# A change to a kernel

A Trainium2 kernel in raw Bass. Each change is traced through the code before it is run; then its result is given, and at the end why.

## The inputs

From the reference program:

~~~python
D_MODEL = 1024
BATCH = 1
SEQ = 1024
DEPTH = 1
DEC_BATCH = 8
DEC_SEQ = 8
PAST_LEN = 2048
PAGE_SIZE = 128
D_ATTN = D_MODEL // 2
D_CONV = D_MODEL - D_ATTN
HEAD_DIM = 64
N_HEADS = D_ATTN // HEAD_DIM
N_KV_HEADS = 2
KV_DIM = N_KV_HEADS * HEAD_DIM
WINDOW = 128
BLOCK = 128
CONV_WIDTH = 31
CONV_GROUPS = 8
MEM_LEN = 256
MEM_HEADS = 4
MEM_HEAD_DIM = D_MODEL // MEM_HEADS
N_GROUPS = 4
EXPERTS_PER_GROUP = 8
N_EXPERTS = N_GROUPS * EXPERTS_PER_GROUP
TOP_K = 2
D_EXPERT = D_MODEL // 4
D_IN = D_ATTN + 2 * KV_DIM + 2 * D_CONV
EPS = 1e-6
NEG_INF = -1e30
kernel_name = 'hymba_swa_conformer_hmoe_step'
~~~

The reference program's inputs, by name, type and shape:

~~~text
x_prompt: float32 [1, 1024, 1024]
x_sample: float32 [8, 8, 1024]
cache_swa_k: float32 [1, 8, 128, 2, 64]
cache_swa_v: float32 [1, 8, 128, 2, 64]
state_conv: float32 [1, 8, 30, 512]
cache_mem_k: float32 [1, 8, 256, 4, 256]
cache_mem_v: float32 [1, 8, 256, 4, 256]
mem_prompt: float32 [1, 256, 1024]
norm_mix_g: float32 [1, 1024]
w_in: float32 [1, 1024, 1792]
q_norm_g: float32 [1, 64]
k_norm_g: float32 [1, 64]
attn_sinks: float32 [1, 8]
conv_dw_w: float32 [1, 31, 512]
conv_dw_b: float32 [1, 512]
conv_ln_g: float32 [1, 512]
conv_ln_b: float32 [1, 512]
w_out: float32 [1, 1024, 1024]
norm_xa_g: float32 [1, 1024]
norm_mem_g: float32 [1, 1024]
w_mq: float32 [1, 1024, 1024]
w_mk: float32 [1, 1024, 1024]
w_mv: float32 [1, 1024, 1024]
mq_norm_g: float32 [1, 256]
mk_norm_g: float32 [1, 256]
w_mo: float32 [1, 1024, 1024]
norm_ffn_g: float32 [1, 1024]
w_router_group: float32 [1, 1024, 4]
b_router_group: float32 [1, 4]
w_router_expert: float32 [1, 1024, 32]
b_router_expert: float32 [1, 32]
w_exp_gate: float32 [1, 32, 1024, 256]
w_exp_up: float32 [1, 32, 1024, 256]
w_exp_down: float32 [1, 32, 256, 1024]
~~~

## The kernel

This version passes the check below. Parts that the changes do not touch are left out, as marked.

~~~python
import numpy as np
import concourse.bass as bass
from concourse import mybir
from contextlib import ExitStack
D = 1024
DC = D // 128
SEQ, DEC_B, DEC_T = 1024, 8, 8
NS = DEC_B * DEC_T
NTOK = SEQ + NS
HEADS, HD, KVH = 8, 64, 2
CONV, TAPS = 512, 31
CC = CONV // 128
# ... lines 13 to 15 left out
NG, EPG = 4, 8
NE, FE = 32, 256
NT = 9
PART = 32
NR = 24
OVER = 28
NSLOT = NR + OVER
NB = NR
EVEN = (NB + 1) // 2
POS = 256
SORT_TILE = 5
SLOTS, YBUFS = 6, 3
PAD_TOK = 4096.0
OVER_AT = 7
DVE_TAPS = 23
# ... lines 31 to 33 left out
CAPS = ((7, 5, 4, 4, 4, 3, 3, 3), (4, 3, 3, 3, 3, 3, 2, 2), (4, 3, 3, 3, 2, 2, 2, 2), (4, 3, 2, 2, 2, 2, 2, 2))
def rank_of(g, j):
    return EPG * g + j
COLUMNS = [((3, 4, 0, 2), (2, 5, 0, 2)), ((2, 6, 0, 2), (3, 6, 0, 2)), ((1, 7, 0, 2), (3, 2, 0, 2)), ((3, 5, 0, 2), (0, 0, 0, 2)),
# ... lines 38 to 42 left out
BLOCKS = [0, 20, 1, 21, 22, 15, 11, 16, 2, 7, 3, 13, 14, 12, 23, 8, 4, 9, 19, 17, 18, 5, 10, 6]
FIRST = [rank_of(*b[0][0:2]) for b in COLUMNS]
SECOND = [rank_of(*b[1][0:2]) for b in COLUMNS if len(b) == 2]
FAR = [rank_of(0, 0), rank_of(0, 1)]
# ... lines 47 to 57 stand in the diff
    CAT[_n] = (_at, _at + _w)
    _at += _w
NCONST = _at
def shape_constants():
    c = np.zeros((128, NCONST), np.float32)
    p = np.arange(128)
    def put(name, v):
        c[:v.shape[0], CAT[name][0]:CAT[name][1]] = v
# ... lines 66 to 79 left out
            rows.append(-slope[:, None] / SCALE * dist)
    put("dist_s", np.concatenate(rows + [(j[:, None] == np.arange(4)[None, :]) * 1.0], 1))
# ... lines 82 to 87 stand in the diff
    for s in range(1, NT):
        tok[:, s] = (s - 1) * 128 + p - PAD_TOK
    put("tok", tok)
    put("thr", np.tile(128.0 * np.arange(8)[None, :], (128, 1)))
    put("sel", np.tile(np.array(FIRST + SECOND + FAR, np.float32)[None, :], (128, 1)))
    put("caps", np.tile(32.0 * np.array(CAPS, np.float32).reshape(1, NE), (128, 1)))
    put("o16", np.tile(np.arange(OVER)[None, :], (128, 1)))
# ... lines 95 to 97 left out
def weight_plan():
    need, uses = [], {}
    for n, at in enumerate(BLOCKS):
# ... lines 101 to 103 left out
    slot, count, landed, freed = {}, [0] * SLOTS, {}, {}
# ... lines 105 to 119 left out
def build(nc, i, o):
    f32 = mybir.dt.float32
    i32 = mybir.dt.int32
# ... lines 123 to 126 left out
    with ctx:
# ... lines 128 to 131 left out
        W = sb("W", 38912)
        RIN, ROUT, RMQ, RMO = 0, 14336, 22528, 30720
        G = sb("G", 12800)
        cst = sb("cst", 256)
        ident, meanw = cst[:, 0:128], cst[:, 128:256]
        cvec = sb("cvec", 48)
# ... lines 138 to 143 left out
        LG = sb("LG", NT * 36)
        WR = sb("WR", DC * 36)
        gate_1 = sb("gate_1", 1)
        idxs = sb("idxs", 4, i32)
        samp_i = sb("samp_i", NSLOT, i32)
# ... lines 149 to 154 stand in the diff
        def view(base, off, *dims):
            n = int(np.prod(dims))
            v = base[:, off:off + n]
            if len(dims) == 2:
                return v.rearrange("p (a b) -> p a b", a=dims[0])
            if len(dims) == 3:
                return v.rearrange("p (a b c) -> p a b c", a=dims[0], b=dims[1])
            if len(dims) == 4:
                return v.rearrange("p (a b c d) -> p a b c d", a=dims[0], b=dims[1], c=dims[2])
            return v
# ... lines 165 to 175 left out
        def XB(s):
            return XR[(s + 3) % 4]
# ... lines 178 to 184 left out
        S = view(W, RMO, HEADS, 256)
# ... lines 186 to 215 left out
        Z3 = view(W, ROUT + 3072, D)
        H3 = view(W, ROUT + 4096, DC, 128)
# ... lines 218 to 223 left out
        S2S = view(W, ROUT, 2, MEM)
        OS = view(W, ROUT + 512, 2, MHD)
        PTP = view(W, ROUT + 3072, 4, 4, 128)
        DIAG = view(W, RIN + 8192, TAPS - DVE_TAPS, CC, 128)
        RC_AT = ROUT + 8136 - (NCONST - CAT["tri"][0])
        RC = W[:, RC_AT:ROUT + 8136]
# ... lines 230 to 236 stand in the diff
            v = view(W, _t[0], *dims)
            _t[0] += int(np.prod(dims))
            return v
        down8, T_TOP, T_KEY, T_OG, T_SEL, T_O = tt(8), tt(4), tt(EPG), tt(NG), tt(EPG), tt(2, EPG)
        RO, RP3, RM, RR, RQ, TABLE = tt(2, NE), tt(2, NE), tt(NE), tt(2, POS), tt(2, 2, NE), view(G, 12288, POS)
        T_EXP, T_GATE, T_FLAG, T_SAMP, T_TOK = tt(NG), tt(3), tt(NR), tt(NR), tt(NR)
        CNT, KEY, GCNT, GRANK, RANK, PERM, PSEL, OWN = tt(NE), tt(NE), tt(NG), tt(NG), tt(NE), tt(NE), tt(NSEL + 2), tt(1)
# ... lines 244 to 259 left out
        RRO, RQO = view(G, 9216, 2 * NT, 128), view(G, 11520, 2 * NT, 2, OVER)
        LT, PAIR = view(G, 12544, 128), view(G, 12672, 36)
        gate_s = dwT[:, 0:NSLOT]
        SLOT = [(0, 4096), (6144, 10240), (RMQ, RMQ + 4096), (RMO, RMO + 4096)]
        WGU = [view(W, a, 2, DC, FE) for a, _ in SLOT]
        WGU.append(view(W, RMQ, 2, 8192)[:, :, 6144:8192].rearrange("p g (c f) -> p g c f", c=DC))
# ... lines 266 to 272 stand in the diff
        AT = [view(W, ROUT + 7168 + 256 * r, 2, 128) for r in range(2)]
        B = [ctx.enter_context(nc.psum_tensor(f"bank{k}", [128, 512], f32)) for k in range(8)]
        x1_d = nc.dram_tensor("x1_scratch", [NTOK, D], f32).ap()
        z3_d = nc.dram_tensor("z3_scratch", [NTOK, D], f32).ap()
# ... lines 277 to 287 left out
        V_MEM, V_MIX, V_XA, V_DWB, V_LNG, V_LNB, V_GQ, V_MQ, V_FFN = 0, 8, 16, 24, 28, 32, 36, 37, 39
# ... lines 289 to 291 left out
        M = {n: sem(n) for n in """c_in memg_in small_in bc_in win_in wout_in wmq_in wmo_in dist_in wr_in skv_in rconst_in
# ... lines 293 to 295 left out
            pq_done pub_done qn_ready kn_ready v_ready kvu_out
            ub_sig u_ready qT_done uT_done kT_done qT_ready uT_ready kT_ready
            skt_done skt_ready qp2_zero qp2_ready sst_done sst_ready
            sc_done s_ready nm_ready s_exp p_ready ptA_done ptD_done ptA_ready ptD_ready pvA_done pvD_done otA_ready ot2D_ready
            conv_tap halo ln1_done xc_ready ln_sq ln_diag ln3_done ln2_done lnr_ready ln_rs v_act ln_sig ct_ready wo_done x1_ready
# ... lines 301 to 307 stand in the diff
            "q2_sq": ("mk_sq", 4),
# ... lines 309 to 333 left out
            "mkbA_ready": ("skt_ready", 2),
# ... lines 335 to 342 stand in the diff
            "over_atr": ("at_ready", NB),
            "over_dn": ("dn_done", 2 * NB),
            "over_yA": ("yb_readyA", NB),
            "over_yD": ("yb_readyD", NB),
# ... lines 347 to 381 left out
        wgu_in, zg_in, added = ring("wgu_in", SLOTS), ring("zg_in", 2), ring("added", YBUFS)
# ... lines 383 to 397 left out
        def expert_rows(name, e, c):
            rows = i[name][0, e] if isinstance(e, int) else i[name][0, bass.ds(e, 1)].rearrange("o a b -> (o a) b")
            return rows.rearrange("(p c) n -> p c n", c=c)
        def load_gate_up(eng, e, u):
            eng.dma_start(WGU[u][:, 0], expert_rows("w_exp_gate", e, DC)).then_inc(wgu_in[u], 16)
            eng.dma_start(WGU[u][:, 1], expert_rows("w_exp_up", e, DC)).then_inc(wgu_in[u], 16)
        def load_down(eng, e, u):
# ... lines 405 to 410 stand in the diff
            return dst, src
# ... lines 412 to 420 left out
        def _(sp):
# ... lines 422 to 431 left out
            for name, n in (("norm_mix_g", 8), ("norm_xa_g", 8),
                            ("conv_dw_b", 4), ("conv_ln_g", 4), ("conv_ln_b", 4)):
                sp.dma_start(STAGE[r:r + n, :], i[name][0].rearrange("(c p) -> c p", p=128)).then_inc(M["small_in"], 16)
                r += n
            for half in range(2):
# ... lines 437 to 443 stand in the diff
            for c in range(4):
                sp.dma_start(w_mv[:, 2 * c:2 * c + 2, :], wv[:, 2 * c:2 * c + 2, :]).then_inc(wmv_in[c // 2], 16)
            for s in range(2):
# ... lines 447 to 454 stand in the diff
            for g in range(2):
# ... lines 456 to 471 left out
            for it in range(NT + 2):
# ... lines 473 to 487 left out
                if s1 == 0:
                    sp.wait_ge(M["kn_ready"], 1)
                    sp.wait_ge(M["v_ready"], 1)
                    sp.wait_ge(M["u_ready"], 1)
# ... lines 492 to 496 left out
                if s1 == NT - 1:
                    sp.wait_ge(M["kn_ready"], NT)
                    sp.wait_ge(M["v_ready"], NT)
                    sp.wait_ge(M["u_ready"], NT)
# ... lines 501 to 512 left out
                if 5 <= s3 <= 7:
                    s = s3 - 5
                    sp.wait_ge(x1_out[(s + 3) % 4], 32)
                    sp.dma_start(XB(s)[0:rows_of(s), :], tok_rows(x1_d, s)).then_inc(x1_in[s], 16)
# ... lines 517 to 524 left out
            for it in range(NT + 2):
                s1, s2, s3 = it, it - 1, it - 2
                if it == 0:
                    sp.dma_start(RC, kc[:, CAT["tri"][0]:NCONST]).then_inc(M["rconst_in"], 16)
                if s3 >= 0:
                    sp.wait_ge(M["z3_ready"], AFTER["z3_ready"] + s3 + 1)
                    if s3 <= 4:
                        sp.wait_ge(x2_out[s3 % 4], 16 * (s3 // 4 + 1))
                    sp.dma_start(tok_rows(z3_d, s3), Z3[0:rows_of(s3), :]).then_inc(M["z3_out"], 16)
                if 3 <= it + 2 < NT:
                    if it + 2 == 3:
                        sp.wait_ge(x1_out[2], 48)
                    sp.dma_start(XB(it + 2), tok_rows(x1_d, it + 2)).then_inc(x1_in[(it + 2) % 4], 16)
                if s2 == 0:
                    for b in range(2, DEC_B):
# ... lines 540 to 546 left out
                        else:
                            sp.wait_ge(M["mkb_used"], b + 3) if b < 6 else sp.wait_ge(M["mvb_used"], b - 5)
# ... lines 549 to 554 stand in the diff
                if s1 == NT - 1:
                    sp.wait_ge(M["mvb_used"], DEC_B)
# ... lines 557 to 561 left out
            sp.wait_ge(M["mo_done"], AFTER["mo_done"] + 2 * NT)
            for u in range(3, SLOTS):
# ... lines 564 to 572 stand in the diff
                load_gate_up(sp, expert_id(w), WSLOT[w])
            for n in range(NB):
                if n + 1 < NB and FREED[n + 1]:
                    sp.wait_ge(M["gu_done"], n + 2)
                    for w in FREED[n + 1]:
                        load_gate_up(sp, expert_id(w), WSLOT[w])
                sp.wait_ge(M["dn_done"], 2 * n + 2)
# ... lines 580 to 591 left out
            sp.wait_ge(M["kvu_out"], 16 * (3 * DEC_B + 3))
            sp.wait_ge(M["mem_out"], 64)
        @block.gpsimd
        def _(pool):
# ... lines 596 to 638 left out
                    norm_x(s1 + NT + 3, rows_of(s1 + 1))
            def gather(col, landed, buf):
# ... lines 641 to 646 stand in the diff
                pool.indirect_dma_start(out=ys_flat, out_offset=bass.IndirectOffsetOnAxis(ap=at_s, axis=0), in_=buf, in_offset=None,
                                        bounds_check=NS - 1, oob_is_err=False, compute_op=ALU.add).then_inc(landed, 16)
            def add_block(n):
                at = BLOCKS[n]
                pool.wait_ge(M["yb_readyA"], n + 1)
                pool.wait_ge(M["yb_readyD"], n + 1)
                if n >= 2:
                    wait_add(pool, n - 2)
                add_rows(idx_i[:, at:at + 1], samp_i[:, at:at + 1], YB[n % YBUFS], added[n % YBUFS])
# ... lines 656 to 675 stand in the diff
                for n in range(NB - YBUFS, NB):
                    wait_add(pool, n)
                with pool.Fori(1, OVER + 1) as n:
                    pool.tensor_copy(idxs[:, 0:1], idx_i[:, bass.ds(n + (NR - 1), 1)])
                    pool.tensor_copy(idxs[:, 1:2], samp_i[:, bass.ds(n + (NR - 1), 1)])
                    pool.tensor_copy(gate_1[:, :], gate_s[:, bass.ds(n + (NR - 1), 1)]).then_inc(M["idx_copied"], 1)
                    pool.wait_ge(M["idx_copied"], n)
# ... lines 683 to 693 left out
        def _(pe):
            pe.wait_ge(M["c_in"], 16)
            pe.wait_ge(M["memg_in"], 16)
            pe.transpose(B[6][:, 0:8], STAGE[0:8, :], ident[0:8, 0:8]).then_inc(M["vec_tdone"], 1)
# ... lines 698 to 710 left out
            def product_pair(lhs, chunks, halves):
                for c in range(chunks):
                    done = [pe.matmul(bank[NS * g:NS * g + NS, 0:w.shape[1]], lhs(c), w, start=(c == 0), stop=(c == chunks - 1), skip_group_check=True)
# ... lines 714 to 725 left out
            def ln_variance(s3):
                n3 = rows_of(s3)
# ... lines 728 to 731 left out
            def turn_early(b, mt):
# ... lines 733 to 737 left out
                for half, done in enumerate(("mkb_tA", "mkb_tD")):
# ... lines 739 to 741 left out
                    mm.then_inc(M[done], 1)
            def ln_spread(s3):
                n3 = rows_of(s3)
                pe.wait_ge(M["ln_diag"], s3 + 1)
                pe.matmul(B[7][:, 256:256 + n3], meanw[0:n3, :], LND[0:n3, 0:n3], start=True, stop=True).then_inc(M["ln3_done"], 1)
            for m in range(2):
# ... lines 748 to 751 left out
                for c in range(DC):
                    if m == 0 and c % 2 == 0:
                        pe.wait_ge(wmk_in[c // 2], 16)
                    for half in range(2):
                        mm = pe.matmul(B[2 + half][:, :], HT[:, c, :], w_mk[:, c, 512 * half:512 * half + 512], start=(c == 0), stop=(c == DC - 1))
# ... lines 757 to 763 stand in the diff
                        mm = pe.transpose(B[6][:, 64 + 32 * c:64 + 32 * c + TAPS], DWS[0:TAPS, c * 128:(c + 1) * 128], ident[0:TAPS, 0:TAPS])
                    mm.then_inc(M["vec_tdone"], 1)
# ... lines 766 to 787 left out
            for it in range(NT + 2):
                s1, s2, s3 = it, it - 1, it - 2
                if s1 < NT:
# ... lines 791 to 794 left out
                    if s1:
                        pe.wait_ge(M["u_ready"], s1)
                    turn_z(s1 + 2, n1, (5, 4) if s1 else (1, 0))
                if s1 == NT:
                    pe.wait_ge(M["ptA_ready"], copies_before(s1 - 1))
                    pe.wait_ge(M["ptD_ready"], s1 - 1)
                    pe.wait_ge(M["u_ready"], s1)
                    turn_z(NT + 2, NS, (5, 4))
                if 0 <= s2 < NT:
# ... lines 804 to 811 left out
                    pe.transpose(B[3][:, 256:256 + n2], KN[0:n2, :], ident[0:n2, 0:n2]).then_inc(M["kT_done"], 1)
# ... lines 813 to 815 left out
                    pe.wait_ge(M["u_ready"], s2 + 1)
# ... lines 817 to 824 left out
                    if s2 == 0:
                        for b in range(DEC_B):
                            rows, at = slice(32 * (b % 4), 32 * (b % 4) + 32), 256 * (b // 4)
# ... lines 828 to 834 left out
                    else:
                        for j in range(4):
                            for kt in ([0] if s2 >= 2 else []) + [1]:
                                for kv in range(KVH):
                                    part = slice(64 * kv, 64 * kv + 64)
                                    at = 256 * (j % 2) + 128 * kt
# ... lines 841 to 843 left out
                if 0 <= s3:
                    n3 = rows_of(s3)
# ... lines 846 to 913 left out
                if 0 <= s2 < NT:
# ... lines 915 to 922 left out
                    for k, kt in enumerate(kts):
# ... lines 924 to 927 left out
                        bank = B[2 if s2 == NT - 1 else 4] if k else B[0]
# ... lines 929 to 981 left out
            def turn_memory(b):
                pe.wait_ge(mk_in[b % 2], 16 * (b // 2 + 1))
                for mt in range(2):
                    for half, (got, done) in enumerate((("mkbA_ready", "mkb_tA"), ("mkbD_ready", "mkb_tD"))):
# ... lines 986 to 989 left out
                        bank = B[(4 if mt == 0 else 0) + half]
# ... lines 991 to 1001 left out
            def table_part(bank, c, n4):
                for k in range(2):
                    lo = 64 * c + NE * k
# ... lines 1005 to 1018 left out
            def router(s3):
                n3 = rows_of(s3)
                wr = view(WR, 0, DC, 36)
                pe.wait_ge(M["wr_in"], 32)
                for c in range(DC):
                    if c % 4 == 0:
                        pe.wait_ge(M["h3_ready"], AFTER["h3_ready"] + 2 * s3 + c // 4 + 1)
                    lo = 64 * (c % 2)
                    mm = pe.matmul(B[1][lo:lo + 36, 0:n3], wr[:, c, :], H3[:, c, 0:n3], start=(c < 2), stop=(c >= DC - 2), skip_group_check=True)
                mm.then_inc(M["rt_done"], 1)
            def router_turn(s3):
                n3 = rows_of(s3)
# ... lines 1031 to 1043 left out
            for it in range(1, NT + 3):
# ... lines 1045 to 1054 left out
                if 0 <= s2 < NT:
# ... lines 1056 to 1067 left out
                    if s2 == 0:
                        pe.wait_ge(M["qp2_ready"], DEC_B)
                        pe.wait_ge(M["mk0_ready"], 8)
                        for b in range(DEC_B):
# ... lines 1072 to 1080 left out
                            at = 256 * (b // 4)
# ... lines 1082 to 1145 left out
                if 0 <= s3 < NT:
                    n3 = rows_of(s3)
                    pe.wait_ge(M["z3_ready"], AFTER["z3_ready"] + s3 + 1)
# ... lines 1149 to 1175 left out
                elif s3 == NT - 1:
                    route_table(s4)
# ... lines 1178 to 1206 stand in the diff
                    for c in range(2):
                        for lo, hi, u in tiles:
                            mm = pe.matmul(B[6 + half][lo:hi, :], AT[par][:, c, lo:hi], WD[u][:, c, 512 * half:512 * half + 512], start=(c == 0), stop=(c == 1), skip_group_check=True)
# ... lines 1210 to 1212 left out
                    u = WSLOT[w]
                    pe.wait_ge(landed[u], base[u] + each * LANDED[w])
# ... lines 1215 to 1221 stand in the diff
                    gate_up(tiles_of(n + 1), 1 - p).then_inc(M["gu_done"], 1)
                pe.wait_ge(M["ab_ready"], n + 1)
                if n == 3:
                    pe.wait_ge(M["r_taken"], AFTER["r_taken"] + 1)
                if n == OVER_AT + 1:
                    pe.wait_ge(M["over_ready"], 1)
# ... lines 1228 to 1236 stand in the diff
                    pe.matmul(B[5][:, 353:353 + NE], R_ROOM[0:32, :], ident[0:NE, 0:NE], start=True, stop=True).then_inc(M["r_base"], 1)
                pe.wait_ge(M["at_ready"], n + 1)
                if n == OVER_AT:
                    pe.wait_ge(M["r_rows"], AFTER["r_rows"] + NT + 1)
                    for k in range(2 * NT):
                        mm = pe.matmul(B[5 - p][:, 256:256 + 2 * OVER], RRO[:, k, :], RQO[:, k, :, :], start=(k == 0), stop=(k == 2 * NT - 1))
                    mm.then_inc(M["r_table"], 1)
                if n:
                    pe.wait_ge(M["yb_readyA"], n)
                    pe.wait_ge(M["yb_readyD"], n)
# ... lines 1247 to 1260 stand in the diff
            pe.wait_ge(M["yb_readyD"], NB)
# ... lines 1262 to 1272 stand in the diff
                    mm.then_inc(M["over_at"], 1)
                    pe.wait_ge(M["over_atr"], AFTER["over_atr"] + n)
# ... lines 1275 to 1280 left out
        def _(act):
            act.wait_ge(M["vec_tdone"], 1)
            act.activation(cvec[:, 0:8], B[6][:, 0:8], ACT.Copy).then_inc(M["vec_ready"], 1)
# ... lines 1284 to 1287 left out
            for m in range(2):
# ... lines 1289 to 1293 left out
                if m == 0:
                    act.wait_ge(M["vec_tdone"], 2)
                    act.activation(cvec[:, 8:NV], B[6][:, 8:NV], ACT.Copy).then_inc(M["vec_ready"], 1)
# ... lines 1297 to 1309 left out
            def root(dst, src, count, done):
                act.activation(dst, src, ACT.Sqrt, bias=eps_col[0:dst.shape[0], :], scale=1.0 / count).then_inc(M[done], 1)
# ... lines 1312 to 1314 left out
            def build_diagonals(c0, c1):
                for c in range(c0, c1):
                    for t in range(TAPS - DVE_TAPS):
                        at = c * TAPS + DVE_TAPS + t
                        act.activation(DIAG[:, t, c, :], ident, ACT.Copy, scale=dwT[:, at:at + 1]).then_inc(M["diag_ready"], 1)
            def keys_turned(b):
                for mt in range(2):
                    for half, done in enumerate(("mkb_tA", "mkb_tD")):
                        act.wait_ge(M[done], AFTER[done] + 2 * b + mt + 1)
# ... lines 1324 to 1344 left out
            for it in range(NT + 2):
# ... lines 1346 to 1383 left out
                if 0 <= s3:
                    n3 = rows_of(s3)
# ... lines 1386 to 1429 left out
                if 0 <= s2 < NT:
# ... lines 1431 to 1433 left out
                    for k, kt in enumerate(kts):
# ... lines 1435 to 1440 left out
                        else:
                            bank = B[2 if s2 == NT - 1 else 4] if k else B[0]
# ... lines 1443 to 1576 left out
        def _(dve):
# ... lines 1578 to 1582 left out
            def gain(v, n, rows=128):
                return cvec[:, v:v + n][:, :, None].to_broadcast([128, n, rows])
# ... lines 1585 to 1776 left out
                    dve.tensor_tensor(U[0:n1, :], B[5][held(s1, True), :], U[0:n1, :], ALU.mult).then_inc(M["u_ready"], 1)
# ... lines 1778 to 1825 left out
            def route_hot(s3):
                n = rows_of(s3)
                lg, top, key, sel = LG[0:n, 36 * s3:36 * s3 + 36], T_TOP[0:n, :], T_KEY[0:n, :], T_SEL[0:n, :]
# ... lines 1829 to 1854 left out
            def route_rows(s4):
# ... lines 1856 to 1862 left out
                dve.tensor_scalar(RR[0:n, 1, :], iota[0:n, :], keep[:, 1:2], None, ALU.is_equal).then_inc(M["r_rows"], 1)
# ... lines 1864 to 1883 left out
            def place_blocks(dst, bank):
# ... lines 1885 to 1887 left out
                lo, hi = LATE_FIRST[0], LATE_FIRST[-1] + 1
                dve.tensor_copy(dst[0:64, lo:hi], near[64:128, lo:hi])
                dve.tensor_copy(dst[0:96, FAR_FIRST:FAR_FIRST + 1], far[0:96, 0:1])
                lo, hi = HALVES[0], HALVES[-1] + 1
                link(dve.tensor_copy(dst[64:128, lo:hi], second[0:64, lo:hi]))
                for q in range(4):
                    lo, hi = QUARTER[q][0], QUARTER[q][-1] + 1
                    dve.tensor_copy(dst[96:128, lo:hi], second[32 * q:32 * q + 32, lo:hi])
                lo = QUARTER[4][0]
                return dve.tensor_copy(dst[96:128, lo:lo + 1], far[0:32, 1:2])
            def route_sort():
# ... lines 1899 to 1903 left out
                keys = KEY.rearrange("p (g e) -> p g e", g=NG)
                link(dve.tensor_tensor(ABOVE, keys[:, :, None, :].to_broadcast([128, NG, EPG, EPG]), keys[:, :, :, None].to_broadcast([128, NG, EPG, EPG]), ALU.is_gt))
                ranks = RANK.rearrange("p (g e) -> p g e", g=NG)
                link(dve.tensor_reduce(ranks, ABOVE, X, ALU.add))
                link(dve.scalar_tensor_tensor(ranks, bc(GRANK, EPG, 2), float(EPG), ranks, ALU.mult, ALU.add))
# ... lines 1909 to 1915 stand in the diff
                link(dve.tensor_reduce(cap_e[0:NE, :], KEY[0:NE, :], X, ALU.add))
# ... lines 1917 to 1919 left out
            def route_add(s4):
                dve.wait_ge(M["r_table"], AFTER["r_table"] + s4 + 1)
                if s4 < NT - 1:
                    link(dve.tensor_tensor(TABLE, TABLE, B[3][:, 64:64 + POS], ALU.add))
                if s4 == SORT_TILE:
# ... lines 1925 to 1935 stand in the diff
                dve.wait_ge(M["r_gtable"], 1)
                dve.tensor_tensor(TABLE[2 * NE:4 * NE, :], TABLE[2 * NE:4 * NE, :], B[6][2 * NE:4 * NE, 64:64 + POS], ALU.add).then_inc(M["r_tt"], 1)
                samples(T_SAMP, T_FLAG, T_TOK)
                dve.tensor_copy(samp_i[:, 0:NR], T_SAMP)
# ... lines 1940 to 1943 left out
            for it in range(1, NT + 3):
# ... lines 1945 to 1950 left out
                if 0 <= s2 < NT:
# ... lines 1952 to 1959 left out
                    if s2 == 0:
                        for b in range(2, DEC_B):
                            for mt in range(2):
                                dve.wait_ge(M["mkb_tD"], AFTER["mkb_tD"] + 2 * b + mt + 1)
                                dve.wait_ge(M["mkb_used"], b - 1)
                                dve.tensor_copy(MKTB[b % 2][:, 4:8, mt * 128:(mt + 1) * 128], B[5 if mt == 0 else 1][:, :].rearrange("p (c t) -> p c t", c=4)).then_inc(M["mkbD_ready"], 1)
                if 0 <= s3 < NT:
                    n3 = rows_of(s3)
                    dve.wait_ge(M["z3_rs"], AFTER["z3_rs"] + s3 + 1)
# ... lines 1969 to 1975 stand in the diff
                    if s2 == 0:
                        dve.wait_ge(M["mkb_used"], DEC_B)
# ... lines 1978 to 1988 left out
                        dve.wait_ge(M["mvb_used"], DEC_B)
# ... lines 1990 to 2016 left out
                if 0 <= s3 < NT:
                    for half in range(2):
                        dve.wait_ge(M["z3t_done"], AFTER["z3t_done"] + 2 * s3 + half + 1)
# ... lines 2020 to 2026 stand in the diff
                    route_add(s4)
# ... lines 2028 to 2048 left out
                if 0 <= s3 < NT:
                    dve.wait_ge(M["rtt_done"], AFTER["rtt_done"] + s3 + 1)
                    dve.tensor_tensor(LG[0:n3, 36 * s3:36 * s3 + 36], B[1][0:n3, 256:292], br_bc[0:n3, :], ALU.add).then_inc(M["lg_ready"], 1)
# ... lines 2052 to 2055 left out
                if s4 == SORT_TILE:
                    dve.wait_ge(M["r_eid"], AFTER["r_eid"] + 1)
                    dve.tensor_scalar(rid_i[0:1, :], B[1][0:1, 64:64 + NE], PAD_TOK, None, ALU.add).then_inc(M["eid_ready"], 1)
            def route_counts():
# ... lines 2060 to 2064 left out
                dve.tensor_copy(ROV[0:32, :], R_CNT[0:32, 0:1].to_broadcast([32, 128])).then_inc(M["r_ov"], 1)
            def route_bases():
                dve.wait_ge(M["r_base"], 1)
                link(dve.tensor_copy(RBASE, B[5][:, 320:353]))
                dve.tensor_copy(R_CAP, B[5][:, 353:353 + NE]).then_inc(M["r_taken"], 1)
# ... lines 2070 to 2102 left out
            def route_rest(n):
# ... lines 2104 to 2116 left out
                elif n == OVER_AT:
                    dve.wait_ge(M["r_table"], AFTER["r_table"] + NT + 1)
                    got = B[5 - n % 2][:, 256:256 + 2 * OVER].rearrange("p (k e) -> p k e", k=2)
                    link(dve.tensor_scalar(R_TOK, got[:, 0, :], PAD_TOK, None, ALU.add))
                    dve.tensor_copy(idx_i[:, NR:NSLOT], R_TOK)
# ... lines 2122 to 2131 stand in the diff
            def expert_step(n):
                p = n % 2
                dve.wait_ge(M["gu_exp"], n + 1)
                if n >= 2:
                    dve.wait_ge(M["at_done"], n - 1)
# ... lines 2137 to 2157 stand in the diff
                    dve.wait_ge(added[0], n * 32 + (ADDS0 - 32))
                    dve.wait_ge(M["over_dn"], AFTER["over_dn"] + n * 2)
# ... lines 2160 to 2185 left out
~~~

## The check

Each version is built for the chip and then run in the instruction-level simulator with its race detector on. The run must end, and the outputs must be finite and agree with the reference within bounds. A version can fail by a data race, a semaphore race, a deadlock, NaN or inf, wrong values, a read of memory that it has not written, or a refusal by the build. The simulator fills memory that was never written with NaN and refuses most reads of bytes that still belong to an earlier tile.

## Change 1, to the kernel above

~~~diff
--- before.py
+++ after.py
@@ -47,11 +47,12 @@
 LATE_FIRST = [k for k, b in enumerate(COLUMNS) if b[0][2] == 2]
 FAR_FIRST = [b[0] for b in COLUMNS].index((0, 0, 4, 3))
 HALVES = [k for k, b in enumerate(COLUMNS) if len(b) == 2 and b[1][3] == 2]
-assert BLOCKS[0] == 0 and [c[2:4] for c in COLUMNS[0]] == [(0, 2), (0, 2)]
+assert [c[2:4] for c in COLUMNS[BLOCKS[0]]] == [(0, 2), (0, 2)]
+QMAX = max(max(c) for c in CAPS)
 QUARTER = [[k for k, b in enumerate(COLUMNS) if len(b) == 2 and b[1][2:4] == (q, 1)] for q in range(5)]
 NSEL = len(FIRST) + len(SECOND)
 CONSTS = [("ident", 128), ("mean", 128), ("dist", 256), ("dist_s", 772), ("tri", 128), ("sel", NSEL + 2), ("caps", NE), ("ones", 128),
-          ("iota", POS), ("tri33", 33), ("tok", NT), ("thr", 8), ("o16", OVER)]
+          ("iota", POS), ("seg", 1), ("tri33", 33), ("tok", NT), ("thr", 8), ("o16", OVER)]
 CAT = {}
 _at = 0
 for _n, _w in CONSTS:
@@ -82,6 +83,7 @@
     put("tri", (p[:, None] < p[None, :]) * 1.0)
     put("ones", np.ones((128, 128)))
     put("iota", np.tile(np.arange(POS)[None, :], (128, 1)))
+    put("seg", (p // 32)[:, None])
     put("tri33", (np.arange(32)[:, None] < np.arange(33)[None, :]) * 1.0)
     tok = np.zeros((128, NT))
     tok[:NS, 0] = SEQ + t - PAD_TOK
@@ -149,6 +151,7 @@
         idx_i = sb("idx_i", NSLOT, i32)
         eid_i = sb("eid_i", OVER + 1, i32)
         rid_i = sb("rid_i", NE, i32)
+        seg_i = WR[:, 0:QMAX * NE].bitcast(i32)
         cap_e = sb("cap_e", 1)
         mhalf = sb("mhalf", 1)
         st = sb("st", 96)
@@ -230,7 +233,7 @@
         def rc(name):
             lo = CAT[name][0] - CAT["tri"][0]
             return RC[:, lo:lo + CAT[name][1] - CAT[name][0]]
-        tri, sel, caps, ones, iota, tri33, tok, thr, o16 = (rc(n) for n in ("tri", "sel", "caps", "ones", "iota", "tri33", "tok", "thr", "o16"))
+        tri, sel, caps, ones, iota, seg, tri33, tok, thr, o16 = (rc(n) for n in ("tri", "sel", "caps", "ones", "iota", "seg", "tri33", "tok", "thr", "o16"))
         LG3 = view(LG, 0, NT, 36)
         _t = [ROUT + 6144]
         def tt(*dims):
@@ -266,7 +269,9 @@
         WGU.append(view(G, 4096, 2, DC, FE))
         WD = [view(W, a, 2, D) for _, a in SLOT] + [view(W, 12288, 2, D), view(G, 2048, 2, D)]
         ZG = [view(W, ROUT + 1024 * r, D) for r in range(2)]
-        HG = [view(W, ROUT + 2048 + 1024 * r, DC, 128) for r in range(2)]
+        HG = [view(W, ROUT + 2048 + 1024 * r, 4, DC, 32) for r in range(2)]
+        PARTED = view(W, ROUT + 3072, D)
+        GB = view(W, 12288, D)
         YB = [view(W, ROUT + 4096 + 1024 * r, D) for r in range(2)] + [Z]
         EB = [view(W, ROUT + 6144 + 256 * r, FE) for r in range(2)]
         AB = [view(W, ROUT + 6656 + 256 * r, FE) for r in range(2)]
@@ -301,7 +306,7 @@
             mkb_used mvb_used ptp_zero os_ready oT_done
             z3_out
             r_tot r_cnt r_ov r_base r_arg route_ready over_ready
-            idx_copied zt4_done hg_ready gu_done gu_exp ab_ready at_done at_ready dn_done yb_readyA yb_readyD
+            idx_copied over_t hg_ready gu_done gu_exp ab_ready at_done at_ready dn_done yb_readyA yb_readyD
             gate_ready r_gates r_gtable mk0_ready diag_ready fold_done dve""".split()}
         AFTER, ALIAS = {}, {}
         for name, (first, count) in {
@@ -335,8 +340,10 @@
             "mkb_tA": ("skt_done", 2),
             "mkb_tD": ("sst_done", 2),
             "mkbD_ready": ("halo", NT - 1),
-            "over_t": ("zt4_done", 2 * NB),
-            "over_h": ("hg_ready", 2 * NB),
+            "over_h": ("hg_ready", NB),
+            "gb_in": ("pub_done", NT),
+            "r_cols": ("uT_done", NT),
+            "over_p": ("u_ready", NT),
             "over_gu": ("gu_done", NB),
             "over_e": ("gu_exp", NB),
             "over_at": ("at_done", NB),
@@ -405,6 +412,8 @@
             eng.dma_start(WD[u], expert_rows("w_exp_down", e, 2)).then_inc(wdn_in[u], 16)
         def by_row(rows, c):
             return rows.rearrange("p (c f) -> p f c", c=c)
+        def quarters_of(n):
+            return [(q0 + k) * NE + rank_of(g, j) for g, j, q0, count in COLUMNS[BLOCKS[n]] for k in range(count)]
         def spread_pt(mt, b):
             dst = PTP[:, 2 * mt:2 * mt + 2, b, :].rearrange("p g (h q) -> p g h q", h=MH)[:, :, :, DEC_T * b:DEC_T * b + DEC_T]
             src = B[mt][:, 0:256].rearrange("p (g h q) -> p g h q", g=2, h=MH)[:, :, :, DEC_T * b:DEC_T * b + DEC_T]
@@ -437,7 +446,6 @@
                 sp.dma_start(STAGE[V_GQ:V_GQ + 1, 64 * half:64 * half + 64], i["q_norm_g"]).then_inc(M["small_in"], 16)
             sp.dma_start(STAGE[V_MQ:V_MQ + 2, :], i["mq_norm_g"][0].rearrange("(c p) -> c p", p=128)).then_inc(M["small_in"], 16)
             sp.dma_start(DWS[0:TAPS, :], i["conv_dw_w"][0]).then_inc(M["small_in"], 16)
-            sp.dma_start(cvec[:, V_FFN:V_FFN + DC], i["norm_ffn_g"][0].rearrange("(p c) -> p c", c=DC)).then_inc(M["small_in"], 16)
             for dst, name, n in ((GMK, "mk_norm_g", MHD), (gk_bc[:, :], "k_norm_g", HD), (sink_bc[:, :], "attn_sinks", HEADS),
                                  (br_bc[:, 0:NG], "b_router_group", NG), (br_bc[:, NG:36], "b_router_expert", NE)):
                 sp.dma_start(dst, i[name].to_broadcast([128, n])).then_inc(M["bc_in"], 16)
@@ -447,8 +455,8 @@
                 sp.dma_start(XR[s + 2][0:rows_of(s), :], x_rows(s)).then_inc(x_in[s + 2], 16)
             load_rows(sp, w_in, i["w_in"][0], M["win_in"])
             wr = view(WR, 0, DC, 36)
-            sp.dma_start(wr[:, :, 0:NG], i["w_router_group"][0].rearrange("(p c) n -> p c n", c=DC)).then_inc(M["wr_in"], 16)
-            sp.dma_start(wr[:, :, NG:36], i["w_router_expert"][0].rearrange("(p c) n -> p c n", c=DC)).then_inc(M["wr_in"], 16)
+            sp.dma_start(wr[:, :, 0:NG], i["w_router_group"][0].rearrange("(c p) n -> p c n", c=DC)).then_inc(M["wr_in"], 16)
+            sp.dma_start(wr[:, :, NG:36], i["w_router_expert"][0].rearrange("(c p) n -> p c n", c=DC)).then_inc(M["wr_in"], 16)
             sp.wait_ge(M["mk_done"], 4)
             sp.dma_start(SK, i["cache_swa_k"][0].rearrange("b s h d -> s b (h d)")).then_inc(M["skv_in"], 16)
             sp.dma_start(SV, i["cache_swa_v"][0].rearrange("b s h d -> s b (h d)")).then_inc(M["skv_in"], 16)
@@ -549,6 +557,8 @@
                             sp.wait_ge(mv_in[b % 4], 16)
                         sp.dma_start(MVB[b], i["cache_mem_v"][0, b].rearrange("(h p) e d -> p h (e d)", p=128)).then_inc(mv_in[b % 4], 16)
                     load_mo(4, DC)
+                    sp.wait_ge(M["mkb_used"], DEC_B)
+                    sp.dma_start(GB, i["norm_ffn_g"].to_broadcast([128, D])).then_inc(M["gb_in"], 16)
                 if 0 <= s2 < NT:
                     sp.wait_ge(M["x2_ready"], AFTER["x2_ready"] + 2 * s2 + 2)
                     sp.dma_start(y_rows(s2), XB(s2)[0:rows_of(s2), :]).then_inc(x2_out[s2 % 4], 16)
@@ -564,9 +574,11 @@
                 if u == 5:
                     for k in range(4):
                         sp.wait_ge(x2_out[k], 16 * len(range(k, NT, 4)))
-                    sp.wait_ge(zg_in[0], 16)
-                    sp.wait_ge(zg_in[1], 16)
+                    sp.wait_ge(zg_in[0], 64)
+                    sp.wait_ge(zg_in[1], 64)
                 load_gate_up(sp, expert_id(NEED[u]), u)
+                if u == 4:
+                    sp.wait_ge(M["z3_ready"], AFTER["z3_ready"] + NT)
                 load_down(sp, expert_id(NEED[u]), u)
             sp.wait_ge(M["gu_done"], 1)
             for w in FREED[0]:
@@ -641,6 +653,12 @@
                 pool.indirect_dma_start(out=buf, out_offset=None, in_=z3_d,
                                         in_offset=bass.IndirectOffsetOnAxis(ap=col, axis=0),
                                         bounds_check=NTOK - 1, oob_is_err=False).then_inc(landed, 16)
+            z3_segments = z3_d.rearrange("t (s f) -> (t s) f", s=4)
+            def gather_block(n):
+                for q, col in enumerate(quarters_of(n)):
+                    pool.indirect_dma_start(out=ZG[n % 2][:, 256 * q:256 * q + 256], out_offset=None, in_=z3_segments,
+                                            in_offset=bass.IndirectOffsetOnAxis(ap=seg_i[:, col:col + 1], axis=0),
+                                            bounds_check=4 * NTOK - 1, oob_is_err=False).then_inc(zg_in[n % 2], 16)
             def add_rows(at_p, at_s, buf, landed):
                 pool.indirect_dma_start(out=yp_flat, out_offset=bass.IndirectOffsetOnAxis(ap=at_p, axis=0), in_=buf, in_offset=None,
                                         bounds_check=SEQ - 1, oob_is_err=False, compute_op=ALU.add).then_inc(landed, 16)
@@ -656,20 +674,19 @@
             pool.wait_ge(M["z3_out"], 16 * NT)
             for n in range(2):
                 pool.wait_ge(M["route_ready"], n + 1)
-                gather(idx_i[:, BLOCKS[n]:BLOCKS[n] + 1], zg_in[n], ZG[n])
+                gather_block(n)
             for n in range(NB + 3):
                 if n + 2 < NB:
-                    pool.wait_ge(M["zt4_done"], 2 * n + 2)
-                    at = BLOCKS[n + 2]
-                    gather(idx_i[:, at:at + 1], zg_in[n % 2], ZG[n % 2])
+                    pool.wait_ge(M["hg_ready"], n + 1)
+                    gather_block(n + 2)
                 if n == 3:
                     pool.wait_ge(M["gate_ready"], 1)
                     for k in range(4):
                         pool.wait_ge(x2_out[k], 16 * len(range(k, NT, 4)))
                 if n >= 3:
                     add_block(n - 3)
-            pool.wait_ge(zg_in[0], 16 * EVEN)
-            pool.wait_ge(M["zt4_done"], 2 * NB)
+            pool.wait_ge(zg_in[0], 64 * EVEN)
+            pool.wait_ge(M["hg_ready"], NB)
             pool.wait_ge(M["over_ready"], 1)
             total = pool.value_load(eid_i[0:1, OVER:OVER + 1], min_val=0, max_val=OVER + 1)
             with pool.If(total > 1):
@@ -757,7 +774,7 @@
                         if c == DC - 1:
                             mm.then_inc(M["mk_done"], 1)
                 if m == 0:
-                    pe.wait_ge(M["small_in"], 16 * 10)
+                    pe.wait_ge(M["small_in"], 16 * 9)
                     pe.wait_ge(M["vec_ready"], 1)
                     pe.transpose(B[6][:, 0:NV], STAGE[0:NV, :], ident[0:NV, 0:NV])
                     for c in range(CC):
@@ -1178,29 +1195,34 @@
                     router_turn(s3)
                 if s4 == SORT_TILE:
                     expert_numbers()
+            def place_segments(q0, q1):
+                for q in range(q0, q1):
+                    for s in range(4):
+                        mm = pe.matmul(B[4][PART * s:PART * s + PART, NE * q:NE * q + NE], TABLE[0:2 * NE, PART * q:PART * q + PART], PERM[0:2 * NE, :], start=True, stop=True, skip_group_check=True)
+                mm.then_inc(M["r_cols"], 1)
             pe.wait_ge(M["r_tt"], AFTER["r_tt"] + 1)
+            place_segments(0, 2)
+            place_segments(2, QMAX)
             place(B[3], 0)
             pe.wait_ge(M["r_tot"], 1)
             pe.matmul(B[5][0:32, 256:257], RA, ones[:, 0:1], start=True, stop=True).then_inc(M["r_cnt"], 1)
             last_gates()
             pe.wait_ge(M["r_tt"], AFTER["r_tt"] + 2)
             place(B[6], 2 * NE)
-            def turn_rows(n, u, rows_in, count, banks=(0, 1)):
-                pe.wait_ge(rows_in, count)
+            def turn_rows(n):
+                pe.wait_ge(M["over_p"], AFTER["over_p"] + n)
                 for half in range(2):
                     for c in range(4):
                         k = 4 * half + c
-                        mm = pe.transpose(B[half][:, c * 128:(c + 1) * 128], ZG[u][:, k * 128:(k + 1) * 128], ident)
+                        mm = pe.transpose(B[half][:, c * 128:(c + 1) * 128], PARTED[:, k * 128:(k + 1) * 128], ident)
                     yield mm
             def tiles_of(n):
                 slots = [WSLOT[rank_of(*chunk[0:2])] for chunk in COLUMNS[BLOCKS[n]] for _ in range(chunk[3])]
                 return [(PART * k, PART * k + PART, u) for k, u in enumerate(slots)]
-            def gate_up(tiles, par, upper=0):
+            def gate_up(tiles, par):
                 for c in range(DC):
-                    if c == DC // 2 and upper:
-                        pe.wait_ge(M["hg_ready"], upper)
                     for lo, hi, u in tiles:
-                        mm = pe.matmul(B[2 + par][lo:hi, :], HG[par][:, c, lo:hi], WGU[u][:, :, c, :], start=(c == 0), stop=(c == DC - 1), skip_group_check=True)
+                        mm = pe.matmul(B[2 + par][lo:hi, :], HG[par][:, lo // PART, c, :], WGU[u][:, :, c, :], start=(c == 0), stop=(c == DC - 1), skip_group_check=True)
                 return mm
             def down(tiles, par):
                 for half in range(2):
@@ -1215,7 +1237,7 @@
             def expert_step(n):
                 p = n % 2
                 if n + 1 < NB:
-                    pe.wait_ge(M["hg_ready"], n * 2 + 4)
+                    pe.wait_ge(M["hg_ready"], n + 2)
                     weights_of(n + 1, wgu_in, 32, [0] * SLOTS)
                     if n:
                         pe.wait_ge(M["ab_ready"], n)
@@ -1228,9 +1250,6 @@
                 for c in range(2):
                     mm = pe.transpose(B[4 + p][:, c * 128:(c + 1) * 128], AB[p][:, c * 128:(c + 1) * 128], ident)
                 mm.then_inc(M["at_done"], 1)
-                if n + 2 < NB:
-                    for mm in turn_rows(n, p, zg_in[p], (n // 2 + 2) * 16):
-                        mm.then_inc(M["zt4_done"], 1)
                 if n == 2:
                     pe.wait_ge(M["r_ov"], 1)
                     pe.matmul(B[5][:, 320:353], ROV[0:32, :], tri33[0:32, :], start=True, stop=True)
@@ -1247,14 +1266,9 @@
                 weights_of(n, wdn_in, 16, WDN_AFTER)
                 for mm in down(tiles_of(n), p):
                     mm.then_inc(M["dn_done"], 1)
-            pe.wait_ge(M["route_ready"], 2)
-            for mm in turn_rows(0, 0, zg_in[0], 16):
-                mm.then_inc(M["zt4_done"], 1)
             pe.wait_ge(M["hg_ready"], 1)
             weights_of(0, wgu_in, 32, [0] * SLOTS)
-            gate_up(tiles_of(0), 0, 2).then_inc(M["gu_done"], 1)
-            for mm in turn_rows(1, 1, zg_in[1], 16):
-                mm.then_inc(M["zt4_done"], 1)
+            gate_up(tiles_of(0), 0).then_inc(M["gu_done"], 1)
             for n in range(NB):
                 expert_step(n)
             pe.wait_ge(M["yb_readyA"], NB)
@@ -1262,11 +1276,11 @@
             total = pe.value_load(eid_i[0:1, OVER:OVER + 1], min_val=0, max_val=OVER + 1)
             with pe.If(total > 1):
                 with pe.Fori(1, OVER + 1) as n:
-                    for mm in turn_rows(0, 0, zg_in[0], n * 16 + 16 * EVEN):
+                    for mm in turn_rows(n):
                         mm.then_inc(M["over_t"], 1)
                     pe.wait_ge(M["over_h"], AFTER["over_h"] + n * 2)
                     pe.wait_ge(wgu_in[0], n * 32 + 32 * LOADS[0])
-                    gate_up([(0, 128, 0)], 0).then_inc(M["over_gu"], 1)
+                    gate_up([(PART * k, PART * k + PART, 0) for k in range(4)], 0).then_inc(M["over_gu"], 1)
                     pe.wait_ge(M["ab_ready"], n + NB)
                     for c in range(2):
                         mm = pe.transpose(B[4][:, c * 128:(c + 1) * 128], AB[0][:, c * 128:(c + 1) * 128], ident)
@@ -1909,7 +1923,7 @@
                 own4 = RR[:, 1, 0:128]
                 link(dve.tensor_tensor(own4.rearrange("p (k e) -> p k e", k=4), ident.rearrange("p (k e) -> p k e", k=4), bc(RANK, 4, 1), ALU.mult))
                 link(dve.tensor_reduce(OWN, own4, X, ALU.add))
-                dve.tensor_scalar(PERM[0:NE, :], iota[0:NE, 0:NE], OWN[0:NE, :], None, ALU.is_equal).then_inc(M["r_perm"], 1)
+                dve.tensor_scalar(PERM[0:2 * NE, :], iota[0:2 * NE, 0:NE], OWN[0:2 * NE, :], None, ALU.is_equal).then_inc(M["r_perm"], 1)
                 link(dve.tensor_scalar(PSEL, sel, OWN, None, ALU.is_equal))
                 dve.wait_ge(M["r_perm"], AFTER["r_perm"] + 1)
                 link(dve.tensor_tensor(KEY[0:NE, :], PERM[0:NE, :], caps[0:NE, :], ALU.mult))
@@ -1925,11 +1939,12 @@
                     link(dve.tensor_copy(CNT, B[3][:, 320:320 + NE]))
                 if s4 == NT - 1:
                     dve.tensor_tensor(TABLE[0:2 * NE, :], TABLE[0:2 * NE, :], B[3][0:2 * NE, 64:64 + POS], ALU.add).then_inc(M["r_tt"], 1)
+                    for k, (lo, hi) in enumerate(((0, 2 * NE), (2 * NE, QMAX * NE))):
+                        dve.wait_ge(M["r_cols"], AFTER["r_cols"] + k + 1)
+                        dve.tensor_scalar(seg_i[:, lo:hi], B[4][:, lo:hi], 4.0, seg, ALU.mult, ALU.add).then_inc(M["route_ready"], 1)
                     dve.wait_ge(M["r_place"], AFTER["r_place"] + 1)
-                    dve.tensor_copy(idx_i[0:64, 0:1], B[3][0:64, 320:321])
-                    dve.tensor_copy(idx_i[64:128, 0:1], B[3][0:64, 320 + NR:321 + NR]).then_inc(M["route_ready"], 1)
                     link(place_blocks(T_TOK, B[3]))
-                    dve.tensor_copy(idx_i[:, 1:NR], T_TOK[:, 1:NR]).then_inc(M["route_ready"], 1)
+                    dve.tensor_copy(idx_i[:, 0:NR], T_TOK)
                 else:
                     dve.sem_inc(M["r_acc"], 1)
             def last_gates():
@@ -1969,7 +1984,9 @@
                     if s3:
                         dve.wait_ge(M["z3_out"], 16 * s3)
                         dve.wait_ge(M["z3t_done"], AFTER["z3t_done"] + 2 * s3)
-                    dve.tensor_scalar(by_row(Z3[0:n3, :], DC), XB(s3)[0:n3, :].rearrange("p (f c) -> p f c", c=DC), st[0:n3, 41:42], None, ALU.mult).then_inc(M["z3_ready"], 1)
+                    if s3 == 0:
+                        dve.wait_ge(M["gb_in"], AFTER["gb_in"] + 16)
+                    dve.scalar_tensor_tensor(Z3[0:n3, :], XB(s3)[0:n3, :], st[0:n3, 41:42], GB[0:n3, :], ALU.mult, ALU.mult).then_inc(M["z3_ready"], 1)
                 if 0 <= s4 < NT - 2:
                     route_hot(s4)
                 if 0 <= s2 < NT:
@@ -2020,7 +2037,7 @@
                         if s3:
                             dve.wait_ge(M["rt_done"], AFTER["rt_done"] + s3)
                         src = B[1 - half][:, :].rearrange("p (c t) -> p c t", c=4)[:, :, 0:n3]
-                        dve.tensor_tensor(H3[:, 4 * half:4 * half + 4, 0:n3], src, gain(V_FFN + 4 * half, 4, n3), ALU.mult).then_inc(M["h3_ready"], 1)
+                        dve.tensor_copy(H3[:, 4 * half:4 * half + 4, 0:n3], src).then_inc(M["h3_ready"], 1)
                 if s2 >= NT and s4 < NT - 1:
                     route_shares(s4)
                 if s4 >= 0:
@@ -2122,10 +2139,17 @@
                     samples(R_EID, R_FLAG, R_TOK)
                     dve.tensor_copy(samp_i[:, NR:NSLOT], R_EID)
                     dve.tensor_copy(gate_s[:, NR:NSLOT], got[:, 1, :]).then_inc(M["over_ready"], 1)
-            def take_rows(banks, buf, done, count, ready):
+            def turn_segments(n):
+                dve.wait_ge(zg_in[n % 2], 64 * (n // 2 + 1))
+                for q in range(4):
+                    a = dve.transpose(HG[n % 2][:, q], ZG[n % 2][:, 256 * q:256 * q + 256].rearrange("p (f c) -> p c f", c=DC))
+                a.then_inc(M["hg_ready"], 1)
+            def take_rows(n):
+                dve.wait_ge(zg_in[0], n * 16 + 64 * EVEN)
+                dve.tensor_copy(by_row(PARTED, DC), ZG[0].rearrange("p (f c) -> p f c", c=DC)).then_inc(M["over_p"], 1)
                 for half in range(2):
-                    dve.wait_ge(done, count + half)
-                    dve.tensor_tensor(buf[:, 4 * half:4 * half + 4, :], B[half][:, :].rearrange("p (c t) -> p c t", c=4), gain(V_FFN + 4 * half, 4), ALU.mult).then_inc(ready, 1)
+                    dve.wait_ge(M["over_t"], n * 2 - 1 + half)
+                    dve.tensor_copy(HG[0][:, :, 4 * half:4 * half + 4, :], B[half][:, :].rearrange("p (c q t) -> p q c t", c=4, q=4)).then_inc(M["over_h"], 1)
             def activate(p, e, a, gate):
                 return dve.scalar_tensor_tensor(by_row(a, 2), B[2 + p][:, FE:2 * FE].rearrange("p (f c) -> p f c", c=2), gate,
                                                 e.rearrange("p (f c) -> p f c", c=2), ALU.mult, ALU.mult)
@@ -2137,21 +2161,21 @@
                 at = BLOCKS[n]
                 activate(p, EB[p], AB[p], gate_s[:, at:at + 1]).then_inc(M["ab_ready"], 1)
                 if n + 2 < NB:
-                    take_rows(None, HG[p], M["zt4_done"], n * 2 + 5, M["hg_ready"])
+                    turn_segments(n + 2)
                 if n >= YBUFS:
                     wait_add(dve, n - YBUFS)
                 dve.wait_ge(M["dn_done"], n * 2 + 2)
                 dve.tensor_copy(YB[n % YBUFS][:, 512:1024], B[7][:, :]).then_inc(M["yb_readyD"], 1)
                 route_rest(n)
-            take_rows(None, HG[0], M["zt4_done"], 1, M["hg_ready"])
-            take_rows(None, HG[1], M["zt4_done"], 3, M["hg_ready"])
+            turn_segments(0)
+            turn_segments(1)
             for n in range(NB):
                 expert_step(n)
             dve.wait_ge(M["over_ready"], 1)
             total = dve.value_load(eid_i[0:1, OVER:OVER + 1], min_val=0, max_val=OVER + 1)
             with dve.If(total > 1):
                 with dve.Fori(1, OVER + 1) as n:
-                    take_rows(None, HG[0], M["over_t"], n * 2 + (2 * NB - 1), M["over_h"])
+                    take_rows(n)
                     dve.wait_ge(M["over_e"], AFTER["over_e"] + n)
                     dve.wait_ge(M["idx_copied"], n)
                     activate(0, EB[0], AB[0], gate_1[:, 0:1]).then_inc(M["ab_ready"], 1)
~~~

### Trace

1. The diff, hunk by hunk.
   - Constants: `QMAX` is the largest cap, 7, and a one-column constant `seg` = p // 32 is added.
   - `seg_i` is laid over `WR[:, 0:224]` as int32.
   - `HG` becomes [4 quarters, 8 chunks, 32]. `PARTED` is W at ROUT+3072, which is `HG[1]`. `GB` is W 12288..13312.
   - Semaphores: `zt4_done` goes and `over_t` becomes its own semaphore. `over_h`, `gb_in`, `r_cols` and `over_p` are aliases.
   - SP: one small load is removed (count 10 to 9), router weights are laid out "(c p)", `GB` is loaded, and `zg_in` waits become 64.
   - Pool: four segment gathers per block, released by `hg_ready`.
   - PE: `place_segments` into B[4]. `turn_rows` now serves overflow only. `gate_up` reads the new `HG`.
   - DVE: `PERM` covers 64 rows, `seg_i` is built from B[4], Z3 carries the gain, H3 is a plain copy, and block tokens are turned by a DVE transpose.

2. Are feature orders consistent? Z3 is now in natural order, so chunk c of its transpose holds features 128c+p. The router weights `"(c p) n -> p c n"` agree. The gain is now in Z3 through `GB`, and the H3 multiply by the gain is gone, so it is applied once.

3. Do the segment gathers give the layout of the expert weights? `expert_rows` puts feature 8p+c on partition p, chunk c. Partition p = 32s+t gathers row 4·tok+s of `z3_segments`, features 256s..256s+255 of token t. The view `"p (f c) -> p c f"` gives for each c a 32×32 block whose entry (t, f) is feature 256s+8f+c. The 32×32 transpose puts it on partition 32s+f, so the feature is 8(32s+f)+c = 8p+c. This agrees. The Trainium skill (VectorE page) says DVE transposes independent 32×32 blocks, which is what is needed here.

4. Is `PERM` right on 64 rows? `own4` multiplies `ident` viewed as four blocks of 32 by `RANK`, so `OWN[p]` is the rank of expert p mod 32 on every row. `PERM[0:64]` therefore sums both 32-row halves of the token table, as intended. `TABLE` columns run to 32·7 = 224, inside 256. How empty entries become an out-of-range token is set in lines left out; the old index copy took the placed value with no added offset, and the new one scales that kind of value.

5. Gather counts. Four DMAs of 16 give 64 per block. Trip n = 0 waits 64 on `zg_in[0]`, n = 2 waits 128, n = 22 waits 64·12 = 768 = `64 * EVEN`. Block n+2's gathers are issued only after `hg_ready` ≥ n+1, which DVE raises after waiting for all four landings of block n and turning them. No later increment can fill an earlier count, and `ZG` is free by then.

6. `HG` reuse. `turn_segments(n + 2)` follows DVE's wait `gu_exp >= n+1`, so `gate_up(n)` has finished reading `HG[p]`. `hg_ready` reaches n+2 before PE's `gate_up(tiles_of(n + 1))`: blocks 0 and 1 are turned up front, block 23 at n = 21. There is no cycle: turning block n+2 needs gathers released by `hg_ready` n+1, already given.

7. `small_in`: five loads in the loop, two halves, `V_MQ`, `DWS`: 9, and PE waits 144. This closes.

8. `seg_i` over `WR`: the last PE reader is `router(NT-1)`. DVE waits `rtt_done` for that tile before it adds the last logits, and builds `seg_i` only at s4 = NT-1, a later trip. The old weights are dead.

9. `GB`: loaded after `mkb_used` reaches 8, read at s3 = 0 after `gb_in`. `WD[4]` overwrites it after `z3_ready` reaches its last count. What else held W 12288..13312 at that moment is in lines left out.

10. Overflow: `over_p` n releases PE's transposes from `PARTED`, `over_t` 2n-1 and 2n release the copies into `HG[0]`, and `over_h` 2n releases `gate_up`. The next write to `PARTED` follows DVE's own wait on `over_t` 2n. The pool's overflow gather waits are left out.

11. B[4] in `place_segments`. PE runs `place_segments(0, 2)` and then at once `place_segments(2, QMAX)`. Between them stands only the increment `mm.then_inc(M["r_cols"], 1)`. The first call is 8 matmuls into columns 0..63 on the four quadrants. The second is 20 matmuls into columns 64..223 of the same bank, all four quadrants.
    On DVE, k = 0 waits `r_cols` ≥ AFTER+1, then runs `dve.tensor_scalar(seg_i[:, lo:hi], B[4][:, lo:hi], 4.0, seg, ...)` with lo, hi = 0, 64, reading 128 partitions of B[4].
    Does anything keep PE's second group from running during that read? PE waits on nothing from DVE before it; its next wait is after both calls, and `route_ready` is not read by PE here. Does anything keep DVE until the second group ends? Its wait asks for the first increment only. So the read and up to 20 writes are unordered and, since the increment releases DVE while PE goes straight on, they overlap.

12. Do disjoint columns excuse it? The Trainium skill (PSUM page) says a TensorE write and a VectorE read in one bank × 32-partition quadrant at once raise `PSUM_COLLISION`, even at disjoint columns, with wrong data for the reader. The kernel itself keeps to this elsewhere. At n = 3 PE waits `r_taken` before transposing into B[5] columns 0..255, though DVE reads columns 320..384. At n = 8 it waits `over_ready` before using B[4] columns 0..255, though the pending read is at 256 and up. The split for k has no such wait.

13. The rest of that stretch: the second `seg_i` piece waits for `r_cols` +2, and PE has then moved on to `place(B[3], 0)`, another bank. `TABLE[0:64]` is read after `r_tt`, and its gate rows 64..127 are added later.

14. Weighing. Data layout, counts and reuse of `ZG` and `HG` hold in the printed lines. The hidden uses of the `GB` region and the pool's overflow waits stay open. The fault in step 11 is on every run's path, before the first expert block, and no semaphore closes it. The forecast is a PSUM bank conflict on B[4] between PE's second segment group and DVE's first read.

Verdict before the run: it fails with a data race (chance of passing: 12 in 100).

### Result

The version failed with a data race.

~~~text
PsumBankConflict: PSUM bank conflict (core 0): DVE READ(bank4) and the earlier PE WRITE(bank4) both use PSUM bank 4, partitions 0-31, and nothing orders them: the earlier instruction is PE instruction #2323 and engine DVE is only synchronized with PE instructions through #2310.
Prior Instruction I-5014 :  PE Matmult out=[dt.float32@bank4_set+160:[[512, 32], [1, 32]]] in=[dt.float32@W_set+21511:[[38912, 64], [1, 32]], dt.float32@G_set+12448:[[12800, 64], [1, 32]]] start_tensor_calc=True stop_tensor_calc=True tile_size=(64, 32) tile_position=(0, 0) 
Current Instruction I-11813 : DVE TensorScalarPtr wait:S[uT_done]>=10 out=[dt.int32@WR_set:[[288, 128], [1, 64]]] in=[dt.float32@bank4_set:[[512, 128], [1, 64]], 4, dt.float32@W_set+22393:[[38912, 128], [1, 1]]] op0=AluOpType.mult reverse0=False op1=AluOpType.add reverse1=False apply_transpose=False is_tensor_scalar_addr=False is_scalar_tensor_tensor=False is_tensor_tensor_scan=False negate_second_output=False  update:S[route_ready]++1
~~~

## Trying a fix

Step 11 found this. PE #2323, writing `bank4_set+160` (q = 5), belongs to `place_segments(2, QMAX)`; DVE reads columns 0..63 after `uT_done` >= 10, the first `r_cols`, covering PE only to #2310. PE must wait for `route_ready` 1 between the calls, keeping the early first piece.

~~~diff
--- before.py
+++ after.py
@@ -1203,4 +1203,5 @@
             pe.wait_ge(M["r_tt"], AFTER["r_tt"] + 1)
             place_segments(0, 2)
+            pe.wait_ge(M["route_ready"], 1)
             place_segments(2, QMAX)
             place(B[3], 0)
~~~

DVE raises `route_ready` 1 on the read itself, so PE's second group now follows it, and DVE's second read already waits for that group. No cycle arises: the first read needs only the first group. The second `route_ready` comes later from the same engine. The open risk is a fault hidden until now: values through the segment gathers, the first DVE transposes, or the pool's overflow waits in left-out lines. Chance of passing: 77 in 100.

The patched version passed the check.

The run confirms that the wait on `route_ready` 1 closes the conflict without a deadlock. It cures the fault, giving up the overlap of PE's second group with DVE's first read. "PE must wait" is too strong: DVE's k = 0 pass could instead wait for both `r_cols` increments, losing the early first piece. The patched version was not run on a chip, and no run tested the other hunks alone.

## Why change 1 failed

The PSUM page of the Trainium skill says that software must keep a TensorE write and a VectorE read apart by bank × quadrant, not by column. Before the change DVE copied indices from `B[3]` only after `r_place`, and no segment columns stood in `B[4]`; the split brought in a reader that starts between two groups. By that page a chip would raise `PSUM_COLLISION` and could return wrong data if the accesses coincide.

The trace in hindsight. Step 11 decided it: "Its wait asks for the first increment only", with nothing from DVE holding PE's later matmuls. Step 12 rightly rejected the disjoint columns. Step 6 rests on left-out ScalarE lines for `gu_exp`, step 4 on the hidden source of the table's values, and steps 9 and 10 on hidden lines. The patched version keeps the `GB` and gather lines, which settles the `GB` doubt for the simulator run; whether the overflow loop ran there is not printed.

To carry over. When a change splits a producer into groups so that a reader can start on the first, check that the later PE groups either wait for the VectorE or ScalarE read or write no PSUM bank × 32-partition quadrant that it is reading, because disjoint columns of one bank × quadrant still conflict.
